# A change to a kernel

A Trainium2 kernel in raw Bass. Each change is traced through the code before it is run; then its result is given, and at the end why.

## The inputs

From the reference program:

~~~python
D_MODEL = 1024
BATCH = 1
SEQ = 512
DEPTH = 1
DEC_BATCH = 8
DEC_SEQ = 1
PAST_LEN = 2048
PAGE_SIZE = 128
HEAD_DIM = 64
MIX_WIDTH = D_MODEL
SGU_GROUPS = (MIX_WIDTH // 2) // HEAD_DIM
ATT_HEADS = (MIX_WIDTH // 2) // HEAD_DIM
SGU_WIDTH = SGU_GROUPS * HEAD_DIM
ATT_WIDTH = ATT_HEADS * HEAD_DIM
PROJ_COLS = 2 * SGU_WIDTH + 3 * ATT_WIDTH
CHUNK = 128
BLOCK = 128
DILATED_PATTERNS = ((128, 1), (512, 4), (2048, 16))
MAX_WINDOW = 2048
ROPE_THETA = 10000.0
N_EXPERT_GROUPS = 4
EXPERTS_PER_GROUP = 8
N_EXPERTS = N_EXPERT_GROUPS * EXPERTS_PER_GROUP
EXPERT_TOP_K = 2
D_EXPERT = 128
EPS = 1e-6
kernel_name = "hybrid_sgu_dilated_attn_hmoe_step"
_drawn_inputs = setup_inputs
def setup_inputs(seed: int = 0) -> dict:
    key = jax.random.key(seed)
    ks = jax.random.split(key, 20)
    f32 = jnp.float32
    nrm = lambda k, shape, scale: jax.random.normal(k, shape, f32) * scale
    buf = min(MAX_WINDOW, PAST_LEN)
    return {
        "x_prompt": nrm(ks[0], (BATCH, SEQ, D_MODEL), 1.0),
        "x_sample": nrm(ks[1], (DEC_BATCH, DEC_SEQ, D_MODEL), 1.0),
        "cache_win_k": nrm(ks[2], (DEPTH, DEC_BATCH, buf, ATT_HEADS, HEAD_DIM), 1.0),
        "cache_win_v": nrm(ks[3], (DEPTH, DEC_BATCH, buf, ATT_HEADS, HEAD_DIM), 1.0),
        "ln1_g": 1.0 + nrm(ks[4], (DEPTH, D_MODEL), 0.02),
        "w_in": nrm(ks[5], (DEPTH, D_MODEL, PROJ_COLS), D_MODEL ** -0.5),
        "sgu_norm_g": 1.0 + nrm(ks[6], (DEPTH, SGU_GROUPS, HEAD_DIM), 0.02),
        "sgu_w": nrm(ks[7], (DEPTH, SGU_GROUPS, CHUNK, CHUNK), CHUNK ** -0.5),
        "sgu_b": 1.0 + nrm(ks[8], (DEPTH, SGU_GROUPS, CHUNK), 0.02),
        "w_out": nrm(ks[9], (DEPTH, MIX_WIDTH, D_MODEL), MIX_WIDTH ** -0.5),
        "ln2_g": 1.0 + nrm(ks[10], (DEPTH, D_MODEL), 0.02),
        "w_router_group": nrm(ks[11], (DEPTH, D_MODEL, N_EXPERT_GROUPS), D_MODEL ** -0.5),
        "b_router_group": nrm(ks[12], (DEPTH, N_EXPERT_GROUPS), 0.01),
        "w_router_expert": nrm(ks[13], (DEPTH, D_MODEL, N_EXPERTS), D_MODEL ** -0.5),
        "b_router_expert": nrm(ks[14], (DEPTH, N_EXPERTS), 0.01),
        "w_gate": nrm(ks[15], (DEPTH, N_EXPERTS, D_MODEL, D_EXPERT), D_MODEL ** -0.5),
        "w_up": nrm(ks[16], (DEPTH, N_EXPERTS, D_MODEL, D_EXPERT), D_MODEL ** -0.5),
        "w_down": nrm(ks[17], (DEPTH, N_EXPERTS, D_EXPERT, D_MODEL), D_EXPERT ** -0.5),
        "lnf_g": 1.0 + nrm(ks[18], (D_MODEL,), 0.02),
    }
def setup_inputs(seed=0):
    import zlib
    import numpy as np
    out = dict(_drawn_inputs(seed))
    spreads = {}
    factors = {'sgu_norm_g': 2.786, 'ln2_g': 2.704, 'b_router_expert': 5.683, 'lnf_g': 2.908}
    for name, (base, spread) in spreads.items():
        noise = np.random.default_rng([zlib.crc32(name.encode()), seed]).standard_normal(out[name].shape)
        drawn = base * np.exp(spread * noise) if base else spread * noise
        out[name] = __import__('jax').numpy.asarray(drawn.astype(out[name].dtype))
    for name, factor in factors.items():
        out[name] = (out[name] * factor).astype(out[name].dtype)
    return out
~~~

## The kernel

This version passes the check below. Parts that the changes do not touch are left out, as marked.

~~~python
from contextlib import ExitStack
import numpy as np
import concourse.bass as bass
from concourse import mybir
F32 = mybir.dt.float32
I32 = mybir.dt.int32
F16 = mybir.dt.float16
ALU = mybir.AluOpType
ACT = mybir.ActivationFunctionType
AX = mybir.AxisListType.X
P = 128
D = 1024
KD = D // P
SEQ = 512
NS = 8
NT = SEQ // P + 1
HEADS, HD = 8, 64
W = HEADS * HD
# ... lines 19 to 27 left out
TOTAL = ROUNDS * PAIRS
# ... lines 29 to 33 left out
H_UP, W_UP = 16.0, 64.0
UNDO = 1.0 / (H_UP * W_UP)
PIECES = 4
# ... lines 37 to 41 left out
C_IOTA = C_LTRI + P
C_M100 = C_IOTA + TOTAL
# ... lines 44 to 49 left out
C_FOLD = C_BIND4 + NS
C_END = C_FOLD + NS
def rows_of(t):
    return P if t < NT - 1 else NS
def constants():
# ... lines 55 to 65 left out
    for t in range(NT):
# ... lines 67 to 71 left out
        c[:, at:at + HD] = np.concatenate([-np.sin(ang), np.sin(ang)], 1) * UNDO
    c[:, C_LTRI:C_LTRI + P] = r[:, None] < r[None, :]
    c[:, C_IOTA:C_IOTA + TOTAL] = np.arange(TOTAL)
    c[:, C_M100:C_M100 + EPG] = np.arange(EPG) - 100
# ... lines 76 to 83 left out
    for part in range(2):
        c[part * NS * HEADS + bh, C_HM + bh % HEADS] = 1
        c[part * NS * HEADS + bh, C_BIND + bh // HEADS] = 1
    c[bh // HEADS, C_BINDT + bh] = 1
    c[r, C_BIND4 + r // 64 * 4 + r % 32 // HEADS] = 1
    for b in range(NS):
        c[b::32, C_FOLD + b] = 1
# ... lines 91 to 97 stand in the diff
for _h in range(2):
    UNITS += [("out", 2 * t + _h) for t in range(3)] + [("part", _h)]
    UNITS += [("out", 2 * t + _h) for t in range(3, NT)]
UNIT = {u: n for n, u in enumerate(UNITS)}
BY_SCALAR = ("v", "u", "part")
GROUP_AT = {"u": 0, "va": W, "q": 2 * W, "k": 3 * W, "v": 4 * W}
W_ORDER = ["q", "k", "va", "v", "u"]
def evacuated(n):
    scalar = UNITS[n][0] in BY_SCALAR
    return scalar, sum((u[0] in BY_SCALAR) == scalar for u in UNITS[:n + 1])
TURNS = [("h", 2 * t + c) for t in ENTRY for c in range(2)]
# ... lines 109 to 111 left out
TURN_BANK = [n % 2 for n in range(TURNS.index(("sgu", 0)))] + [1] * (NT - 1)
TURN_BANK += [n % 2 for n in range(len(TURNS) - len(TURN_BANK))]
TURN = {u: n for n, u in enumerate(TURNS)}
# ... lines 115 to 142 left out
    for kind, t, part in fill_of(n):
        if kind in ("mix", "part") or kind in ("u", "v") and part == KD - 1:
# ... lines 145 to 150 left out
def build(nc, x_prompt, x_sample, cache_k, cache_v, ln1_g, w_in, sgu_g, sgu_wt, sgu_w, sgu_bt, sgu_b,
# ... lines 152 to 157 left out
    with ExitStack() as ctx:
        def sb(name, shape, dt=F32):
            return ctx.enter_context(nc.sbuf_tensor(name, shape, dt))
        def sem(name):
            return ctx.enter_context(nc.semaphore(name))
# ... lines 163 to 166 left out
        big = sb("big", [P, 4 * 6144])
        ident = sb("ident", [P, P])
        ones = sb("ones", [P, P], F16)
# ... lines 170 to 172 left out
        small = sb("small", [P, C_END - C_M100])
# ... lines 174 to 182 left out
        def cut(base, at, *shape):
            n = int(np.prod(shape))
            v = base[:, at:at + n]
            if len(shape) == 2:
                return v.rearrange("p (a b) -> p a b", a=shape[0])
            if len(shape) == 3:
                return v.rearrange("p (a b c) -> p a b c", a=shape[0], b=shape[1])
            return v
# ... lines 191 to 203 left out
        fold = small[:, C_FOLD - C_M100:C_END - C_M100]
        qT = cut(big, 0, 4, SEQ)
        kT = cut(big, 2048, 4, SEQ)
# ... lines 207 to 224 left out
        sin = cut(big, 23552 + NT * HD, NT, HD)
# ... lines 226 to 229 left out
        hT = hflat[:, :].bitcast(F16).rearrange("p (a k n) -> p a k n", a=2, k=KD)
        wg = wflat[:, :].bitcast(F16).rearrange("p (s a k n) -> p s a k n", s=2, a=2, k=KD)
# ... lines 232 to 240 left out
        rows = cut(big, 0, NT, 2, D)
        x_end, gain_end = cut(big, 12288, NT, D), big[:, 12288 + NT * D:12288 + (NT + 1) * D]
# ... lines 243 to 247 left out
        rtmp = cut(att, 0, W)
        vr = cut(vring, 0, 2, NPAT, W)
        h2n = cut(vring, 0, 2, D)
        x_rowsT = [h2T, cut(vring, 2048, KD, P)]
        x_sampleT = sT.rearrange("p a b -> p (a b)")[:, 0:KD * NS].rearrange("p (k b) -> p k b", k=KD)
# ... lines 253 to 258 stand in the diff
        def route(*shape):
            n = int(np.prod(shape))
            v = cut(att, at[0], *shape)
# ... lines 262 to 292 left out
        banks = [ctx.enter_context(nc.psum_tensor(f"bank{i}", [P, 512], F32)) for i in range(8)]
        acc, tp, sbk, ptb, ovb = banks[0:2], banks[2:4], banks[4:6], banks[6], banks[7]
        fin = ptb[:, 512 - 4 * NS:512]
        x_in = [sem(f"x_in{t}") for t in range(NT)]
        gain_in = sem("gain_in")
        ident_in, rope_in, mask_in, consts_in, gv_in, wt_in, wt_mask = [
            sem(n) for n in ("ident_in", "rope_in", "mask_in", "consts_in", "gv_in", "wt_in", "wt_masked")]
        w_loaded = [[sem(f"w_piece{i}_in_{place}") for i in range(PIECES)] for place in "ab"]
        kq_in = [sem(f"keys_and_q_in{i}") for i in range(2)]
        q_stored = sem("q_stored")
        v_in = [sem(f"v_in{i}") for i in range(2)]
        squares, h_ready = sem("squares"), sem("h_ready")
        tp_ready, tp_free_a, tp_free_d = sem("tp_ready"), sem("tp_free_scalar"), sem("tp_free_vector")
        turn_high, w_high, w_split, fin_high = sem("turn_high"), sem("w_high"), sem("w_split"), sem("fin_high")
        va_squared, va_sum, va_root = sem("va_squared"), sem("va_sum"), sem("va_root")
        acc_ready, free_d, free_a = sem("acc_ready"), sem("acc_free_vector"), sem("acc_free_scalar")
        q_ready, k_ready = sem("q_ready"), sem("k_ready")
        s_ready, masked_s, exp_done, p_scaled, p_turned, pt_copied, pv_done, att_high, att_low = [
            sem(n) for n in ("s_ready", "masked_s", "exp_done", "p_scaled", "p_turned", "pt_copied", "pv_done",
                             "att_high", "att_low")]
        ones_set, eps_set, rooted = sem("ones_set"), sem("eps_set"), sem("rooted")
        prods, sums = sem("prods"), sem("sums")
        self_s, st_ready, sall_ready, sexp, sp_ready, stb_ready, ptm_zeroed, ptm_ready, sample_pv, heads_masked, fin_ready, fin_copied = [
# ... lines 316 to 321 stand in the diff
        h2w = [sem(f"h2_written{t}") for t in range(NT)]
        dv, dv_more = sem("vector_step"), sem("vector_step_more_rounds")
        gexp_in, gexp, eexp_in, eexp = sem("gexp_in"), sem("gexp"), sem("eexp_in"), sem("eexp")
        picks, ranks, onehots, tabs, tab_ready, flag_ready, cnt_ready = [
            sem(n) for n in ("picks", "ranks", "onehots", "tabs", "tab_ready", "flag_ready", "cnt_ready")]
        zeroed = sem("zeroed")
        diags_set, rows_gated = sem("diags_set"), sem("rows_gated")
        gu_in = [sem(f"gate_up_in{i}") for i in range(SLOTS)]
        down_in = [sem(f"down_in{i}") for i in range(SLOTS)]
        gidx_copied, sidx_copied = sem("gidx_copied"), sem("sidx_copied")
        x_landed = [sem(f"x_landed{i}") for i in range(2)]
        y_landed = [sem(f"y_landed{i}") for i in range(2)]
        turned, xt_a, xt_d, gu_done, silu_done, hid_done, hid_turned, hid_copied, down_done, y_a, y_d = [
            sem(n) for n in ("turned", "x_copied_scalar", "x_copied_vector", "gate_up_done", "silu_done", "hid_done",
                             "hid_turned", "hid_copied", "down_done", "y_copied_scalar", "y_copied_vector")]
        out_k, out_v, out_s, y_out = sem("out_k"), sem("out_v"), sem("out_s"), sem("y_out")
        rows_in = [sem(f"rows_in{t}") for t in range(NT)]
        mixed, sq3, y_ready = sem("mixed"), sem("sq3"), sem("y_ready")
        x_stored, x_back, gain_back = sem("x_stored"), [sem(f"x_back{t}") for t in range(NT)], sem("gain_back")
# ... lines 341 to 348 left out
        def free_wait(eng, n):
            if n >= 2:
                scalar, count = evacuated(n - 2)
                eng.wait_ge(free_a if scalar else free_d, count)
        def left(eng, unit):
            scalar, count = evacuated(UNIT[unit])
            eng.wait_ge(free_a if scalar else free_d, count)
        def wait_turned_out(eng, unit):
            split, count = turned_out(TURN[unit])
            eng.wait_ge(tp_free_d if split else tp_free_a, count)
# ... lines 359 to 366 left out
        def _(sp):
            sp.dma_start(x[:, 0, :], xp[0]).then_inc(x_in[0], 16)
            sp.dma_start(x[:, 1, :], xp[1]).then_inc(x_in[1], 16)
            def load_w(n):
# ... lines 371 to 374 left out
                elif n >= 1:
                    sp.wait_ge(w_split, PIECES * n)
# ... lines 377 to 391 left out
            def load_v(n):
# ... lines 393 to 395 left out
                for p_, dil in enumerate(DILATIONS):
# ... lines 397 to 402 left out
            sp.dma_start(cos[:, :, :], const[:, C_ROPE:C_ROPE + NT * HD].rearrange("p (t n) -> p t n", t=NT)).then_inc(rope_in, 16)
            sp.dma_start(sin[:, :, :], const[:, C_ROPE + NT * HD:C_LTRI].rearrange("p (t n) -> p t n", t=NT)).then_inc(rope_in, 16)
            load_k(0)
            load_w(1)
            load_k(1)
            sp.dma_start(gvb, sgu_g.partition_broadcast(P)).then_inc(gv_in, 16)
# ... lines 409 to 415 stand in the diff
            sp.dma_start(rbias[:, :], b_router.partition_broadcast(P)).then_inc(consts_in, 16)
            sp.dma_start(bcol[:, :], sgu_bt).then_inc(consts_in, 16)
            sp.dma_start(w00[:, :], sgu_w.partition_broadcast(NS)).then_inc(consts_in, 16)
            sp.dma_start(b0[:, :], sgu_b.partition_broadcast(NS)).then_inc(consts_in, 16)
            sp.wait_ge(q_ready, ENTRY.index(NT - 1) + 1)
# ... lines 421 to 431 left out
            sp.wait_ge(w_split, 4 * PIECES)
# ... lines 433 to 445 left out
            sp.wait_ge(w_split, 7 * PIECES)
            def whole(j):
# ... lines 448 to 452 left out
            sp.wait_ge(acc_ready, UNIT[("mix", 3)] + 1)
# ... lines 454 to 463 left out
            sp.wait_ge(acc_ready, UNIT[("out", 2 * NT - 2)] + 1)
            gate_up_load(sp, 4, 1)
            down_load(sp, 4)
            for t in range(NT):
                left(sp, ("out", 2 * t + 1))
                sp.dma_start(dram_rows(x2_dram, t), x[0:rows_of(t), t, :]).then_inc(x_stored, 16)
            sp.wait_ge(acc_ready, UNIT[("out", 2 * NT - 1)] + 1)
# ... lines 471 to 501 left out
            for t in READ_ORDER:
                sp.dma_start(x_end[0:rows_of(t), t, :], dram_rows(x2_dram, t)).then_inc(x_back[t], 16)
# ... lines 504 to 506 left out
            for t in READ_ORDER:
                n = rows_of(t)
                for k in range(2):
                    at = k * ROWS + t * P
                    sp.dma_start(rows[0:n, t, k], y2_dram[at:at + n, :]).then_inc(rows_in[t], 16)
            for i, t in enumerate(LAST_ORDER):
                sp.wait_ge(y_ready, i + 1)
                sp.dma_start(yp[t] if t < NT - 1 else ys, x_end[0:rows_of(t), t, :]).then_inc(y_out, 16)
            sp.wait_ge(y_out, 16 * NT)
        @block.gpsimd
        def _(pool):
            nc.gpsimd.memset(epsc[:], EPS).then_inc(eps_set, 1)
            nc.gpsimd.memset(ones[:], 1.0).then_inc(ones_set, 1)
# ... lines 520 to 526 stand in the diff
                pool.wait_ge(kq_in[b % 2], 64 * (b // 2 + 1))
                if b >= 1:
                    pool.wait_ge(sums, b)
                nc.gpsimd.tensor_tensor(
                    prod[:, :, :], kring[:, b % 2],
                    qb[:, b % 2, :].unsqueeze(1).to_broadcast([P, NPAT, W]), ALU.mult).then_inc(prods, 1)
# ... lines 533 to 537 left out
            pool.wait_ge(va_ready, NT)
# ... lines 539 to 542 left out
            for t in range(NT):
                pool.wait_ge(h2_ready, t + 1)
                pool.dma_start(h2_dram[t * P:t * P + rows_of(t), :], h2n[0:rows_of(t), t % 2, :]).then_inc(h2w[t], 16)
            pool.wait_ge(acc_ready, UNIT[("out", 2 * NT - 1)] + 1)
# ... lines 547 to 551 left out
            def gather(n, b, first=False):
                if not first:
                    pool.wait_ge(turned, n - 1)
                index = tab[:, n:n + 1] if isinstance(n, int) else idxg[:, b:b + 1]
                if not isinstance(n, int):
                    nc.gpsimd.tensor_copy(index, tab[:, bass.ds(n, 1)]).then_inc(gidx_copied, 1)
# ... lines 558 to 562 left out
            def scatter(n, b):
                index = tab[:, n + TOTAL:n + TOTAL + 1] if isinstance(n, int) else idxs[:, b:b + 1]
                if not isinstance(n, int):
                    nc.gpsimd.tensor_copy(index, tab[:, bass.ds(n + TOTAL, 1)]).then_inc(sidx_copied, 1)
# ... lines 567 to 590 left out
                    work(base)
            for s_, n_ in ((out_k, 32), (out_v, 32), (out_s, 16)):
                pool.wait_ge(s_, n_)
        @block.scalar
# ... lines 595 to 600 stand in the diff
                act.wait_ge(tp_ready, n + 1)
                src = tp[TURN_BANK[n]][:, 0:4 * m].rearrange("p (c m) -> p c m", c=4)
                nc.scalar.activation(dst, src, ACT.Copy).then_inc(tp_free_a, 1)
            def turn_split(unit, dst):
                n = TURN[unit]
                m = dst.shape[-1]
                act.wait_ge(tp_ready, n + 1)
                src = tp[TURN_BANK[n]][:, 0:4 * m].rearrange("p (c m) -> p c m", c=4)
                nc.scalar.activation(dst, src, ACT.Copy, scale=H_UP).then_inc(turn_high, 1)
            def split_high(n, i):
# ... lines 611 to 618 stand in the diff
                return slice(t * P, t * P + rows_of(t))
            def root(sem_, count, v):
                act.wait_ge(sem_, count)
                nc.scalar.activation(v, v, ACT.Sqrt, bias=epsc[0:v.shape[0], :]).then_inc(rooted, 1)
            act.wait_ge(eps_set, 1)
            nc.scalar.activation(stat[:, 71:72], epsc[:, :], ACT.Sqrt)
            def square(t):
                act.wait_ge(x_in[t], 16)
                at = ENTRY.index(t)
                if at >= 2:
                    act.wait_ge(tp_ready, 2 * (at - 1))
                n = rows_of(t)
# ... lines 631 to 633 left out
            def turn_h(t):
                for c in range(2):
                    turn_split(("h", 2 * t + c), hT[:, 0, 4 * c:4 * c + 4, cols(t)])
            square(ENTRY[0])
            square(ENTRY[1])
            split_high(0, 0)
            turn_h(ENTRY[0])
            for i in range(1, PIECES):
                split_high(0, i)
            square(ENTRY[2])
            turn_h(ENTRY[1])
            square(ENTRY[3])
# ... lines 646 to 651 stand in the diff
            for t in range(NT - 1):
                turn(("q", t), qT[:, :, cols(t)])
            def copy_unit(unit, dst):
                n = UNIT[unit]
                act.wait_ge(acc_ready, n + 1)
                nc.scalar.activation(dst, acc[n % 2][0:dst.shape[0], 0:W], ACT.Copy, scale=UNDO).then_inc(free_a, 1)
# ... lines 658 to 677 stand in the diff
                width = P * (TASKS[n][0] + 1)
                act.wait_ge(masked_s, n + 1)
                rows = sp_sb[:, n % 4, 0:width]
                nc.scalar.activation(rows, rows, ACT.Exp, scale=-1.0,
                                     bias=negm[:, n:n + 1], accum_out=den[:, n:n + 1]).then_inc(exp_done, 1)
            def copy_pt(n):
# ... lines 684 to 687 left out
                nc.scalar.activation(pt_sb[:, n % 2, 0:width], ptb[:, 0:width], ACT.Copy).then_inc(pt_copied, 1)
            def high_att(t):
                act.wait_ge(pv_done, 4 * (t + 1))
                nc.scalar.activation(attT[:, 0, :, cols(t)], ovb[:, :].rearrange("p (c m) -> p c m", c=4), ACT.Copy,
                                     scale=H_UP).then_inc(att_high, 1)
            def turn_head(kind, t):
                act.wait_ge(acc_ready, UNIT[("u", t)] + 1)
                turn_split((kind, t), hT[:, 0, 0:4, cols(t)])
            def copy_part(half):
                n = UNIT[("part", half)]
                act.wait_ge(acc_ready, n + 1)
                nc.scalar.activation(partial[half], acc[n % 2][:, :], ACT.Copy).then_inc(free_a, 1)
# ... lines 700 to 724 left out
            nc.scalar.activation(hT[:, 0, 4:8, cols(NT - 1)], fin.rearrange("p (c b) -> p c b", c=4),
                                 ACT.Copy, scale=H_UP).then_inc(fin_high, 1)
# ... lines 727 to 731 left out
            def square2(t, half):
# ... lines 733 to 735 left out
                if t > 0:
                    act.wait_ge(sq2, NT * half + t)
# ... lines 738 to 744 left out
            def turn_x2(t, c):
# ... lines 746 to 750 left out
                elif t == 0:
                    act.wait_ge(acc_ready, UNIT[("mix", 3)] + 1)
# ... lines 753 to 755 left out
            def scale_h2(t):
# ... lines 757 to 759 left out
                rows = h2n[0:n, t % 2, :]
                nc.scalar.activation(rows, rows, ACT.Copy, scale=stat[0:n, 16 + t:17 + t]).then_inc(h2_ready, 1)
# ... lines 762 to 787 left out
            def copy_x(n, b):
                act.wait_ge(turned, n + 1)
                nc.scalar.activation(xT[:, b, 0:4, :], sbk[0][:, :].rearrange("p (k c) -> p k c", k=4),
                                     ACT.Copy).then_inc(xt_a, 1)
            def silu(n, b):
                act.wait_ge(gu_done, n + 1)
                nc.scalar.activation(sg[:, b], (ptb, ovb)[b][:, 0:FE], ACT.Silu).then_inc(silu_done, 1)
            def copy_hidden(n, b):
                act.wait_ge(hid_turned, n + 1)
                nc.scalar.activation(hidT[:, b], (ptb, ovb)[b][:, 2 * FE:2 * FE + P], ACT.Copy).then_inc(hid_copied, 1)
            def copy_y(n, b, first=False):
# ... lines 799 to 801 left out
                nc.scalar.activation(yrow[:, b, 0:512], (acc, tp)[b][0][:, :], ACT.Copy).then_inc(y_a, 1)
# ... lines 803 to 825 left out
        def _(dve):
            steps = {dv: 0, dv_more: 0}
            def step(ins, chain=dv):
                steps[chain] += 1
                ins.then_inc(chain, 1)
                dve.wait_ge(chain, steps[chain])
            V = nc.vector
            def low(unit, dst):
# ... lines 834 to 836 left out
                src = tp[TURN_BANK[n]][:, 0:4 * m].rearrange("p (c m) -> p c m", c=4)
                V.scalar_tensor_tensor(out=dst[:, 1], in0=src, scalar=H_UP, in1=dst[:, 0],
                                       op0=ALU.mult, op1=ALU.subtract).then_inc(tp_free_d, 1)
            def cols(t):
                return slice(t * P, t * P + rows_of(t))
            def low_h(t):
                for c in range(2):
                    low(("h", 2 * t + c), hT[:, :, 4 * c:4 * c + 4, cols(t)])
            def split_low(n, i):
                dve.wait_ge(w_high, PIECES * n + i + 1)
                V.scalar_tensor_tensor(out=wg[:, n % 2, 1, 2 * i:2 * i + 2, :], in0=pieces(n)[i], scalar=W_UP,
                                       in1=wg[:, n % 2, 0, 2 * i:2 * i + 2, :],
                                       op0=ALU.mult, op1=ALU.subtract).then_inc(w_split, 1)
            dve.wait_ge(gain_in, 16)
            def norm(t):
                n, at = rows_of(t), ENTRY.index(t)
                dve.wait_ge(rooted, at + 1)
                step(V.reciprocal(stat[0:n, 5 + t:6 + t], stat[0:n, t:t + 1]))
# ... lines 855 to 877 stand in the diff
                dve.wait_ge(prods, b + 1)
                V.tensor_reduce(sT[:, :, b * HEADS:(b + 1) * HEADS],
                                prod[:, :, :].rearrange("p a (h n) -> p a h n", h=HEADS), AX, ALU.add).then_inc(sums, 1)
            norm(ENTRY[0])
            norm(ENTRY[1])
            low_h(ENTRY[0])
            for i in range(PIECES):
                split_low(0, i)
            low_h(ENTRY[1])
            norm(ENTRY[2])
            norm(ENTRY[3])
            dve.wait_ge(rope_in, 32)
            rope("q", ENTRY[0])
            low_h(ENTRY[2])
# ... lines 892 to 899 stand in the diff
            rope("q", ENTRY[4])
            sum_prod(0)
            for t in range(NT):
                rope("k", t)
                if t < PIECES:
# ... lines 905 to 912 stand in the diff
                V.tensor_reduce(stat[0:NS, 32:40], pr.rearrange("p (h n) -> p h n", h=HEADS), AX, ALU.add).then_inc(self_s, 1)
            def add_mask(n):
                i, h = TASKS[n]
# ... lines 916 to 919 left out
                V.tensor_tensor_reduce(out=sp_sb[:, n % 4, 0:width], in0=sbk[n % 2][:, 0:width],
                                       in1=mask[:, (3 - i) * P:4 * P], scale=-SCALE, scalar=3.0e38,
                                       op0=ALU.add, op1=ALU.min, accum_out=negm[:, n:n + 1]).then_inc(masked_s, 1)
            def scale_p(n):
# ... lines 924 to 926 left out
                rows = sp_sb[:, n % 4, 0:width]
                V.tensor_scalar(rows, rows, den[:, n:n + 1], None, ALU.mult).then_inc(p_scaled, 1)
            def low_att(t):
                dve.wait_ge(att_high, t + 1)
                V.scalar_tensor_tensor(out=attT[:, 1, :, cols(t)], in0=ovb[:, :].rearrange("p (c m) -> p c m", c=4),
# ... lines 932 to 949 stand in the diff
                va(t)
                if t < PIECES:
                    split_low(3, t)
                if t < 3:
                    sum_prod(5 + t)
                if t == 0:
                    own_scores()
                elif t == 1:
# ... lines 958 to 961 left out
            def g8(v):
                return v.unsqueeze(2).to_broadcast([v.shape[0], HEADS, HD])
# ... lines 964 to 966 left out
            def sample_scores():
                dve.wait_ge(st_ready, 1)
                dve.wait_ge(va_ready, NT)
# ... lines 970 to 981 left out
            def sample_columns():
# ... lines 983 to 987 left out
                V.tensor_copy(own, tp[1][0:NS, NPAT * R:(NPAT + 1) * R]).then_inc(ptm_ready, 1)
            def mix(j):
                u = UNIT[("mix", j)]
                dve.wait_ge(acc_ready, u + 1)
                for g in range(2):
                    cols_ = slice((2 * j + g) * HD, (2 * j + g + 1) * HD)
                    src = acc[u % 2][:, g * 256:(g + 1) * 256].rearrange("p (t n) -> p t n", t=4)
                    last = V.scalar_tensor_tensor(out=uu[:, 0:4, cols_], in0=src,
                                                  scalar=bcol[:, 2 * j + g:2 * j + g + 1], in1=uu[:, 0:4, cols_],
                                                  op0=ALU.add, op1=ALU.mult)
                last.then_inc(free_d, 1)
# ... lines 999 to 1005 left out
            for n in range(len(TASKS)):
# ... lines 1007 to 1016 left out
                    scale_p(n + 2)
                if n in SPLIT_AFTER:
                    split_low(*SPLIT_AFTER[n])
# ... lines 1020 to 1026 stand in the diff
                    V.tensor_tensor(wr[:, :, :], wr[:, :, :], gcol[:, :].unsqueeze(2).to_broadcast([P, KD, NG + NE]),
                                    ALU.mult).then_inc(wr_scaled, 1)
                    sample_scores()
                if n == 7:
# ... lines 1031 to 1039 left out
            V.tensor_tensor(h8(masked), h8(tp[0][:, :]), g8(hm2), ALU.mult).then_inc(heads_masked, 1)
            low_att(NT - 2)
            dve.wait_ge(fin_high, 1)
            V.scalar_tensor_tensor(out=hT[:, 1, 4:8, cols(NT - 1)], in0=fin.rearrange("p (c b) -> p c b", c=4),
                                   scalar=H_UP, in1=hT[:, 0, 4:8, cols(NT - 1)],
# ... lines 1045 to 1048 left out
            def add_out(t, half):
                n, u = rows_of(t), UNIT[("out", 2 * t + half)]
                dve.wait_ge(acc_ready, u + 1)
                xh = x[0:n, t, half * 512:(half + 1) * 512]
                V.scalar_tensor_tensor(out=xh, in0=acc[u % 2][0:n, :], scalar=UNDO, in1=xh,
                                       op0=ALU.mult, op1=ALU.add).then_inc(free_d, 1)
# ... lines 1055 to 1156 left out
            def table(part, a, b, bank):
                m = b - a
                dve.wait_ge(tabs, part + 1)
# ... lines 1160 to 1196 left out
            def copy_x(n, b):
                dve.wait_ge(turned, n + 1)
                V.tensor_copy(xT[:, b, 4:8, :], sbk[1][:, :].rearrange("p (k c) -> p k c", k=4)).then_inc(xt_d, 1)
            def hidden(n, b):
                dve.wait_ge(silu_done, n + 1)
                V.tensor_tensor(hid[:, b], (ptb, ovb)[b][:, FE:2 * FE], sg[:, b], ALU.mult).then_inc(hid_done, 1)
            def copy_y(n, b, first=False):
# ... lines 1204 to 1206 left out
                V.tensor_copy(yrow[:, b, 512:1024], (acc, tp)[b][1][:, :]).then_inc(y_d, 1)
# ... lines 1208 to 1256 left out
        def _(pe):
            T = nc.tensor
            def turns(unit, parts):
                n = TURN[unit]
                bank = TURN_BANK[n]
# ... lines 1262 to 1271 left out
            def turn_h(t):
                at = ENTRY.index(t)
                pe.wait_ge(h_ready, at + 1)
                for c in range(2):
                    turns(("h", 2 * t + c), quarter(hbuf[0:rows_of(t), at % 2, :], c * 512))
            def project(unit):
                kind, t = unit
                wait_turned_out(pe, ("h", 2 * t + 1))
                free_wait(pe, UNIT[unit])
                for k in range(KD):
                    if k % 2 == 0:
                        pe.wait_ge(w_split, PIECES * W_ORDER.index(kind) + k // 2 + 1)
                    part_of(unit, k)
            def three_passes(out, tokens, k, place, columns, rows=None):
                for high_low, part in ((0, 0), (0, 1), (1, 0)):
                    ins = T.matmul(out, (hT if rows is None else rows)[:, high_low, k if rows is None else k - 4, tokens],
                                   wg[:, place, part, k, columns],
                                   start=k == 0 and high_low + part == 0, stop=k == KD - 1 and high_low == 1)
                return ins
            def part_of(unit, k):
                kind, t = unit
                u, n = UNIT[unit], rows_of(t)
                ins = three_passes(acc[u % 2][0:n, 0:W], slice(t * P, t * P + n), k, W_ORDER.index(kind) % 2, slice(0, W))
                if k == KD - 1:
                    ins.then_inc(acc_ready, 1)
# ... lines 1297 to 1316 stand in the diff
                    wait_turned_out(pe, ("k", NT - 2))
                else:
                    pe.wait_ge(masked_s, 2 * c)
                for odd in range(2):
                    r = slice(64 * odd, 64 * odd + 64)
                    T.matmul(sbk[odd][:, 0:P * (i + 1)], qT[r, chunk, i * P:(i + 1) * P],
                             kT[r, chunk, 0:P * (i + 1)], start=True, stop=True).then_inc(s_ready, 1)
            def turn_p(n):
# ... lines 1325 to 1327 left out
                for j in range(TASKS[n][0] + 1):
                    ins = T.transpose(ptb[:, j * P:(j + 1) * P], sp_sb[:, n % 4, j * P:(j + 1) * P], ident[:, :])
                ins.then_inc(p_turned, 1)
            def pv(c):
# ... lines 1332 to 1337 left out
                for j in range(i + 1):
                    for odd in range(2):
                        h = 2 * chunk + odd
                        ins = T.matmul(ovb[64 * odd:64 * odd + 64, chunk * P:(chunk + 1) * P],
                                       vv[:, j, h * HD:(h + 1) * HD], pt_sb[:, odd, j * P:(j + 1) * P],
                                       start=j == 0, stop=j == i)
                ins.then_inc(pv_done, 1)
            R = NS * HEADS
# ... lines 1346 to 1352 stand in the diff
            def turn_probs():
                pe.wait_ge(sp_ready, 1)
                for p_ in range(NPAT):
                    T.transpose(tp[1][:, p_ * R:(p_ + 1) * R], sall[:, p_ * P:(p_ + 1) * P], ident[0:R, 0:R])
                T.matmul(tp[1][0:NS, NPAT * R:(NPAT + 1) * R], bind, diag, start=True, stop=True).then_inc(stb_ready, 1)
            def sample_values(n):
# ... lines 1359 to 1363 left out
                for p_ in range(NPAT):
                    for g in range(2):
                        rows = 32 * (2 * g + (n + p_) % 2)
                        ins = T.matmul(tp[0][rows:rows + 32, :], ptm[:, p_, g, 32 * n:32 * n + 32], vr[:, g, p_, :],
                                       start=n == 0 and p_ < 2, stop=n == 3 and p_ > 0)
                if n == 0:
                    for g in range(2):
                        ins = T.matmul(tp[0][64 * g:64 * g + 32, :], own[:, 32 * g:32 * g + 32], vv[0:NS, NT - 1, :],
                                       start=False, stop=False)
                ins.then_inc(sample_pv, 1)
            def mix(j):
                u = UNIT[("mix", j)]
                free_wait(pe, u)
                if j == 0:
                    pe.wait_ge(wt_mask, 1)
                    pe.wait_ge(va_ready, NT)
                for g in range(2):
                    ins = T.matmul(acc[u % 2][:, g * 256:(g + 1) * 256], wt[:, 2 * j + g, :],
                                   vn[:, 0:4, (2 * j + g) * HD:(2 * j + g + 1) * HD], start=True, stop=True)
                ins.then_inc(acc_ready, 1)
            def quarters(what, group):
# ... lines 1385 to 1397 stand in the diff
                left(pe, ("part", what))
                T.matmul(acc[u % 2][0:NS, :], fold, partial[what], start=True, stop=True).then_inc(acc_ready, 1)
            def fill(kind, t, part):
                if kind == "part":
# ... lines 1402 to 1408 stand in the diff
                    sample_values(t)
                    return
                if kind == "mix":
                    mix(t)
                    return
                if part == 0:
                    free_wait(pe, UNIT[(kind, t)])
                    pe.wait_ge(w_split, PIECES * (W_ORDER.index(kind) + 1))
                part_of((kind, t), part)
# ... lines 1418 to 1430 stand in the diff
                if n % 2 == 1 and n + 3 < len(TASKS):
                    scores((n + 3) // 2)
                for piece in fill_of(n):
                    fill(*piece)
# ... lines 1435 to 1442 left out
            def router(t, half):
                n = rows_of(t)
                src = x_rowsT[t % 2] if t < NT - 1 else x_sampleT
                wait_turned_out(pe, ("h2", 2 * t + half))
                if t == 0:
                    pe.wait_ge(fin_copied, 1)
                elif t == 1:
# ... lines 1450 to 1460 left out
            def project_out(t, half):
# ... lines 1462 to 1464 left out
                pe.wait_ge(w_split, PIECES * (6 + half))
# ... lines 1466 to 1470 left out
                ins.then_inc(acc_ready, 1)
# ... lines 1472 to 1530 left out
            def table_sums(part, a, b):
                m = b - a
                for kt in range(2 * NT):
                    n = rows_of(kt % NT)
                    pe.wait_ge(onehots, kt + 1 if part == 0 else 2 * NT + 1)
# ... lines 1536 to 1559 left out
            def turn_hidden(n, b):
                pe.wait_ge(hid_done, n + 1)
                T.transpose((ptb, ovb)[b][:, 2 * FE:2 * FE + P], hid[:, b], ident[:, :]).then_inc(hid_turned, 1)
# ... lines 1563 to 1645 left out
~~~

## The check

Each version is built for the chip and then run in the instruction-level simulator with its race detector on. The run must end, and the outputs must be finite and agree with the reference within bounds. A version can fail by a data race, a semaphore race, a deadlock, NaN or inf, wrong values, a read of memory that it has not written, or a refusal by the build. The simulator fills memory that was never written with NaN and refuses most reads of bytes that still belong to an earlier tile.

## Change 1, to the kernel above

~~~diff
--- before.py
+++ after.py
@@ -91,7 +91,8 @@
     return c
 TILES = range(NT)
 ENTRY = [0, 1, NT - 1, 2, 3]
-UNITS = [("q", t) for t in ENTRY] + [(_kind, t) for _kind in ("k", "va") for t in TILES]
+UNITS = [(_kind, t) for _kind in ("q", "k", "va") for t in range(NT - 1)]
+ENTRY_PARTS = ["q", "k", "va"]
 UNITS += [("v", t) for t in range(NT - 1)] + [("part", "v"), ("u", 0), ("v", NT - 1)]
 UNITS += [("u", t) for t in range(1, NT - 1)] + [("part", "u")]
 UNITS += [("mix", j) for j in range(4)] + [("u", NT - 1)]
@@ -253,6 +254,7 @@
         wt = h2T
         gate_diag = cut(gv, 0, 2, 2, P)
         gvb = gv[:, 0:W]
+        entry_partial = cut(big, 20992, 512)
         partial = {"v": cut(big, 13440, 512), "u": cut(big, 13440, 512), 0: gv[:, 0:512], 1: gv[:, 0:512]}
         sall = gv[0:NS * HEADS, 0:NPAT * P + 1]
         at = [0]
@@ -316,6 +318,8 @@
             sem(n) for n in ("self_s", "st_ready", "sall_ready", "sexp", "sp_ready", "stb_ready", "ptm_zeroed", "ptm_ready",
                              "sample_pv", "heads_masked", "fin_ready", "fin_copied")]
         va_ready, sgu_s_ready = sem("va_ready"), sem("sgu_s_ready")
+        sample_part, sample_part_copied, sample_sum, small_in = [
+            sem(n) for n in ("sample_part", "sample_part_copied", "sample_sum", "small_in")]
         sq2, h2_ready, r_done = sem("sq2"), sem("h2_ready"), sem("router_done")
         gcol_in, wr_scaled, half_ms, times_gain = [sem(n) for n in ("gcol_in", "wr_scaled", "half_ms", "times_gain")]
         rms_inverse, logits_done = sem("rms_inverse"), sem("logits_done")
@@ -409,7 +413,6 @@
             sp.dma_start(mask, const[:, C_MASK:C_MASK + 4 * P]).then_inc(mask_in, 16)
             sp.dma_start(ltri[:, :], const[:, C_LTRI:C_LTRI + P]).then_inc(consts_in, 16)
             sp.dma_start(iota[:, :], const[:, C_IOTA:C_IOTA + TOTAL]).then_inc(consts_in, 16)
-            sp.dma_start(small[:, :], const[:, C_M100:C_END]).then_inc(consts_in, 16)
             by_chunk = w_router.rearrange("p k n -> (p k) n").rearrange("(c p) n -> p c n", p=P)
             sp.dma_start(wr[:, :, :], by_chunk).then_inc(consts_in, 16)
             sp.dma_start(gcol[:, :], ln2_g.rearrange("(c p) -> p c", p=P), allow_slow_non_contiguous=True).then_inc(gcol_in, 16)
@@ -520,7 +523,7 @@
             kp = k_prompt.rearrange("a b (t p) h d -> (a b p) t (h d)", p=P)
             vp = v_prompt.rearrange("a b (t p) h d -> (a b p) t (h d)", p=P)
             for b in range(NS):
-                if b == 5:
+                if b == 6:
                     pool.wait_ge(k_ready, NT)
                     pool.dma_start(kp, kn[:, 0:4, :]).then_inc(out_k, 16)
                     pool.dma_start(k_sample.rearrange("a b t h d -> (a b t) (h d)"), kn[0:NS, 4, :]).then_inc(out_k, 16)
@@ -595,6 +598,7 @@
         def _(act):
             act.dma_start(gain[:, :], ln1_g.partition_broadcast(P)).then_inc(gain_in, 16)
             act.dma_start(ident[:, :], const[:, C_IDENT:C_IDENT + P]).then_inc(ident_in, 16)
+            act.dma_start(small[:, :], const[:, C_M100:C_END]).then_inc(small_in, 16)
             def turn(unit, dst):
                 n = TURN[unit]
                 m = dst.shape[-1]
@@ -611,8 +615,9 @@
                 act.wait_ge(w_loaded[n // 4][i], 16 * (n % 4 + 1))
                 if n >= 2 and i == 0:
                     kind = W_ORDER[n - 2]
-                    last = ("part", kind) if kind in ("v", "u") else (kind, ENTRY[-1] if kind == "q" else NT - 1)
-                    act.wait_ge(acc_ready, UNIT[last] + 1)
+                    act.wait_ge(acc_ready, UNIT[("part", kind) if kind in ("v", "u") else (kind, NT - 2)] + 1)
+                    if kind in ENTRY_PARTS:
+                        act.wait_ge(sample_part, ENTRY_PARTS.index(kind) + 1)
                 nc.scalar.activation(wg[:, n % 2, 0, 2 * i:2 * i + 2, :], pieces(n)[i], ACT.Copy,
                                      scale=W_UP).then_inc(w_high, 1)
             def cols(t):
@@ -646,6 +651,12 @@
             turn_h(ENTRY[2])
             square(ENTRY[4])
             turn_h(ENTRY[3])
+            def copy_entry_part(kind):
+                n = ENTRY_PARTS.index(kind)
+                act.wait_ge(sample_part, n + 1)
+                nc.scalar.activation(entry_partial, (ovb if kind == "va" else sbk[0])[:, :],
+                                     ACT.Copy).then_inc(sample_part_copied, 1)
+            copy_entry_part("q")
             turn_h(ENTRY[4])
             for i in range(PIECES):
                 split_high(1, i)
@@ -658,20 +669,31 @@
             split_high(2, 0)
             for t in range(NT - 2):
                 split_high(2, t + 1)
-                turn(("k", t), kT[:, :, cols(t)])
-            turn(("k", NT - 2), kT[:, :, cols(NT - 2)])
+                if t == 1:
+                    copy_entry_part("k")
+                if t < 2:
+                    turn(("k", t), kT[:, :, cols(t)])
             def va(t):
-                n, rows = UNIT[("va", t)], rows_of(t)
-                act.wait_ge(acc_ready, n + 1)
+                rows = rows_of(t)
+                if t < NT - 1:
+                    act.wait_ge(acc_ready, UNIT[("va", t)] + 1)
+                    z = acc[UNIT[("va", t)] % 2][0:rows, 0:W]
+                else:
+                    act.wait_ge(sample_sum, 3)
+                    z = tp[0][0:rows, 0:W]
                 if t >= 1:
                     act.wait_ge(va_sum, t)
-                z = acc[n % 2][0:rows, 0:W]
                 nc.scalar.activation(sqt[0:rows], z, ACT.Square, scale=UNDO * HD ** -0.5).then_inc(va_squared, 1)
                 act.wait_ge(va_sum, t + 1)
                 r8 = stat[0:rows, 48:56]
                 nc.scalar.activation(r8, r8, ACT.Sqrt, bias=epsc[0:rows, :]).then_inc(va_root, 1)
             for t in range(NT):
+                if t == NT - 2:
+                    copy_entry_part("va")
                 va(t)
+                if t == 0:
+                    turn(("k", 2), kT[:, :, cols(2)])
+                    turn(("k", 3), kT[:, :, cols(3)])
                 if t < PIECES:
                     split_high(3, t)
             def exps(n):
@@ -855,23 +877,31 @@
                 V.scalar_tensor_tensor(out=hbuf[0:n, at % 2, :], in0=x[0:n, t, :], scalar=stat[0:n, 5 + t:6 + t],
                                        in1=gain[0:n, :], op0=ALU.mult, op1=ALU.mult).then_inc(h_ready, 1)
             def rope(kind, t):
-                u = UNIT[(kind, t)]
                 n = rows_of(t)
+                whole = t < NT - 1
+                bank = acc[UNIT[(kind, t)] % 2] if whole else ovb
                 dst = kn[0:n, t] if kind == "k" else (qn[0:n, t % 2] if t < NT - 1 else qs[0:n])
-                z = acc[u % 2][0:n, 0:W].rearrange("p (h n) -> p h n", h=HEADS)
+                z = bank[0:n, 0:W].rearrange("p (h n) -> p h n", h=HEADS)
                 d3 = dst.rearrange("p (h n) -> p h n", h=HEADS)
                 turned_half = ptb[0:n, 0:W]
                 t3 = turned_half.rearrange("p (h n) -> p h n", h=HEADS)
                 half = HD // 2
                 def tb(table, a, b):
                     return table[0:n, t, a:b].unsqueeze(1).to_broadcast([n, HEADS, b - a])
-                dve.wait_ge(acc_ready, u + 1)
+                if whole:
+                    dve.wait_ge(acc_ready, UNIT[(kind, t)] + 1)
+                else:
+                    dve.wait_ge(sample_sum, ENTRY_PARTS.index(kind) + 1)
                 if kind == "q" and 2 <= t < NT - 1:
                     dve.wait_ge(tp_ready, TURN[("q", t - 2)] + 1)
                 V.tensor_tensor(d3, z, tb(cos, 0, HD), ALU.mult)
                 V.tensor_tensor(t3[:, :, 0:half], z[:, :, half:HD], tb(sin, 0, half), ALU.mult)
-                V.tensor_tensor(t3[:, :, half:HD], z[:, :, 0:half], tb(sin, half, HD), ALU.mult).then_inc(free_d, 1)
-                dve.wait_ge(free_d, evacuated(u)[1])
+                ins = V.tensor_tensor(t3[:, :, half:HD], z[:, :, 0:half], tb(sin, half, HD), ALU.mult)
+                if whole:
+                    ins.then_inc(free_d, 1)
+                    dve.wait_ge(free_d, evacuated(UNIT[(kind, t)])[1])
+                else:
+                    step(ins)
                 V.tensor_tensor(dst, dst, turned_half, ALU.add).then_inc(q_ready if kind == "q" else k_ready, 1)
                 dve.wait_ge(q_ready if kind == "q" else k_ready, (ENTRY.index(t) if kind == "q" else t) + 1)
             def sum_prod(b):
@@ -892,8 +922,8 @@
             norm(ENTRY[4])
             rope("q", ENTRY[1])
             low_h(ENTRY[3])
+            rope("q", ENTRY[2])
             low_h(ENTRY[4])
-            rope("q", ENTRY[2])
             for i in range(PIECES):
                 split_low(1, i)
             rope("q", ENTRY[3])
@@ -905,8 +935,7 @@
                     split_low(2, t)
                 if t < 3:
                     sum_prod(1 + t)
-                elif t == NT - 1:
-                    sum_prod(4)
+            sum_prod(4)
             def own_scores():
                 pr = rtmp[0:NS]
                 step(V.tensor_tensor(pr, qs[0:NS], kn[0:NS, 4], ALU.mult))
@@ -932,18 +961,23 @@
                                        scalar=H_UP, in1=attT[:, 0, :, cols(t)],
                                        op0=ALU.mult, op1=ALU.subtract).then_inc(att_low, 1)
             def va(t):
-                n, u = rows_of(t), UNIT[("va", t)]
-                z, inverse_times = [bank[0:n, 0:W] for bank in (acc[u % 2], ptb)]
+                n, whole = rows_of(t), t < NT - 1
+                z = (acc[UNIT[("va", t)] % 2] if whole else tp[0])[0:n, 0:W]
+                inverse_times = ptb[0:n, 0:W]
                 r8, y8 = stat[0:n, 48:56], stat[0:n, 56:64]
                 dve.wait_ge(va_squared, t + 1)
                 V.tensor_reduce(r8, sqt[0:n].rearrange("p (h n) -> p h n", h=HEADS), AX, ALU.add).then_inc(va_sum, 1)
                 dve.wait_ge(va_root, t + 1)
                 step(V.reciprocal(y8, r8))
-                V.scalar_tensor_tensor(out=inverse_times.rearrange("p (h n) -> p h n", h=HEADS),
-                                       in0=z.rearrange("p (h n) -> p h n", h=HEADS), scalar=UNDO,
-                                       in1=y8.unsqueeze(2).to_broadcast([n, HEADS, HD]),
-                                       op0=ALU.mult, op1=ALU.mult).then_inc(free_d, 1)
-                dve.wait_ge(free_d, evacuated(u)[1])
+                ins = V.scalar_tensor_tensor(out=inverse_times.rearrange("p (h n) -> p h n", h=HEADS),
+                                             in0=z.rearrange("p (h n) -> p h n", h=HEADS), scalar=UNDO,
+                                             in1=y8.unsqueeze(2).to_broadcast([n, HEADS, HD]),
+                                             op0=ALU.mult, op1=ALU.mult)
+                if whole:
+                    ins.then_inc(free_d, 1)
+                    dve.wait_ge(free_d, evacuated(UNIT[("va", t)])[1])
+                else:
+                    step(ins)
                 V.tensor_tensor(vn[0:n, t], inverse_times, gvb[0:n], ALU.mult).then_inc(va_ready, 1)
             dve.wait_ge(gv_in, 16)
             for t in range(NT):
@@ -1020,7 +1054,8 @@
                 if n in TURN_AFTER:
                     low_head(*TURN_AFTER[n])
                 if n == 5:
-                    dve.wait_ge(consts_in, 128)
+                    dve.wait_ge(consts_in, 112)
+                    dve.wait_ge(small_in, 16)
                     V.tensor_copy(before_h, ltri[:, :])
                     V.tensor_copy(iota_h, iota[:, 0:P])
                     dve.wait_ge(gcol_in, 16)
@@ -1297,20 +1332,60 @@
             def turn_qk(kind, t):
                 pe.wait_ge(q_ready if kind == "q" else k_ready, (ENTRY.index(t) if kind == "q" else t) + 1)
                 turns((kind, t), quarter(qn[:, t % 2] if kind == "q" else kn[:, t]))
+            def by_quarters(out, group):
+                for i, (high_low, part) in enumerate(((0, 0), (0, 1), (1, 0))):
+                    for j in range(2):
+                        for g in range(4):
+                            ins = T.matmul(out[32 * g:32 * g + NS, :], hT[:, high_low, 2 * g + j, SEQ:SEQ + NS],
+                                           wg[:, group % 2, part, 2 * g + j, :],
+                                           start=i == 0 and j == 0, stop=i == 2 and j == 1)
+                return ins
+            def entry_part(kind):
+                n = ENTRY_PARTS.index(kind)
+                pe.wait_ge(w_split, PIECES * (W_ORDER.index(kind) + 1))
+                if kind == "q":
+                    wait_turned_out(pe, ("h", 2 * NT - 1))
+                if kind == "va":
+                    pe.wait_ge(k_ready, NT)
+                by_quarters(ovb if kind == "va" else sbk[0], n).then_inc(sample_part, 1)
+            def entry_sum(kind):
+                n = ENTRY_PARTS.index(kind)
+                pe.wait_ge(sample_part_copied, n + 1)
+                if kind == "q":
+                    pe.wait_ge(small_in, 16)
+                elif kind == "k":
+                    pe.wait_ge(q_ready, NT)
+                else:
+                    wait_turned_out(pe, ("k", NT - 2))
+                T.matmul((tp[0] if kind == "va" else ovb)[0:NS, :], fold, entry_partial,
+                         start=True, stop=True).then_inc(sample_sum, 1)
+            pe.wait_ge(ones_set, 1)
+            for c in range(4):
+                for bank in (sbk[0], ovb):
+                    T.matmul(bank[:, c * P:(c + 1) * P], ones[:, :], ones[:, :], start=True, stop=True)
             turn_h(ENTRY[0])
             turn_h(ENTRY[1])
-            for i, t in enumerate(ENTRY):
-                project(("q", t))
-                if i + 2 < NT:
-                    turn_h(ENTRY[i + 2])
-                if i >= 2:
-                    turn_qk("q", i - 2)
+            project(("q", 0))
+            turn_h(ENTRY[2])
+            project(("q", 1))
+            turn_h(ENTRY[3])
+            entry_part("q")
+            entry_sum("q")
+            turn_h(ENTRY[4])
+            turn_qk("q", 0)
+            project(("q", 2))
+            turn_qk("q", 1)
+            project(("q", 3))
+            turn_qk("q", 2)
             project(("k", 0))
-            turn_qk("q", NT - 2)
+            turn_qk("q", 3)
             project(("k", 1))
-            for t in range(2, NT):
-                project(("k", t))
-                turn_qk("k", t - 2)
+            project(("k", 2))
+            turn_qk("k", 0)
+            entry_part("k")
+            project(("k", 3))
+            turn_qk("k", 1)
+            entry_sum("k")
             def scores(c):
                 i, chunk = TWOS[c]
                 if c == 0:
@@ -1346,7 +1421,7 @@
             def turn_scores():
                 pe.wait_ge(sums, NS)
                 pe.wait_ge(self_s, 1)
-                pe.wait_ge(consts_in, 128)
+                pe.wait_ge(va_ready, NT)
                 for p_ in range(NPAT):
                     T.transpose(tp[0][0:R, p_ * P:(p_ + 1) * P], sT[:, p_, :], ident[:, :])
                 T.matmul(tp[0][0:R, 384:392], bindT, stat[0:NS, 32:40], start=True, stop=True).then_inc(st_ready, 1)
@@ -1385,13 +1460,7 @@
                 u = UNIT[("part", what)]
                 free_wait(pe, u)
                 pe.wait_ge(w_split, PIECES * (group + 1))
-                for i, (high_low, part) in enumerate(((0, 0), (0, 1), (1, 0))):
-                    for j in range(2):
-                        for g in range(4):
-                            ins = T.matmul(acc[u % 2][32 * g:32 * g + NS, :], hT[:, high_low, 2 * g + j, SEQ:SEQ + NS],
-                                           wg[:, group % 2, part, 2 * g + j, :],
-                                           start=i == 0 and j == 0, stop=i == 2 and j == 1)
-                ins.then_inc(acc_ready, 1)
+                by_quarters(acc[u % 2], group).then_inc(acc_ready, 1)
             def quarters_sum(what, unit):
                 u = UNIT[unit]
                 free_wait(pe, u)
@@ -1402,7 +1471,7 @@
                     quarters(t, W_ORDER.index(t))
                     return
                 if kind == "sum":
-                    pe.wait_ge(consts_in, 128)
+                    pe.wait_ge(consts_in, 112)
                     quarters_sum(t, (t, NT - 1))
                     return
                 if kind == "pv":
@@ -1418,13 +1487,16 @@
             def turn_head(kind, t):
                 left(pe, ("mix", 3))
                 turns((kind, t), quarter(uu[:, t]))
-            for t in range(NT):
-                project(("va", t))
-                if t == 0:
-                    turn_qk("k", NT - 2)
-                    scores(0)
-                elif t == 2:
-                    scores(1)
+            project(("va", 0))
+            turn_qk("k", 2)
+            turn_qk("k", 3)
+            project(("va", 1))
+            scores(0)
+            project(("va", 2))
+            entry_part("va")
+            project(("va", 3))
+            scores(1)
+            entry_sum("va")
             project(("v", 0))
             for n in range(len(TASKS)):
                 turn_p(n)
~~~

### Trace

1. Hunks in order.
- UNITS loses the three t=4 entry units: 12 entry units instead of 15. ENTRY_PARTS is added.
- `entry_partial` is big columns 20992..21503.
- Four semaphores are added: sample_part, sample_part_copied, sample_sum, small_in.
- The `small` load moves from sync (consts_in) to the scalar queue (small_in).
- The GpSimd k store moves from b==5 to b==6.
- `split_high` gets a changed wait.
- Scalar gains `copy_entry_part`; its k turns and `va` are reordered; `va` t=4 reads tp[0].
- Vector `rope` and `va` at t=4 read ovb and tp[0]; the rope order shifts; `sum_prod(4)` leaves the loop.
- consts_in waits go from 128 to 112. `turn_scores` waits va_ready instead of consts_in.
- PE gains `by_quarters`, `entry_part`, `entry_sum`, a ones fill of sbk[0] and ovb, and a new sequence.

2. UNITS. Now q0..q3 = 0..3, k0..k3 = 4..7, va0..va3 = 8..11, v0 = 12. Vector increments free_d in `rope` only `if whole`. The rope order 0,1,4,2,3 gives q0,q1,q2,q3, so free_d = 1..4 as `evacuated` counts; k gives 5..8 and va 9..12. Unit n uses acc[n % 2], and `free_wait` looks at n-2. q_ready still counts by ENTRY.index: 0→1, 1→2, 4→3, 2→4, 3→5, matching the rope order. The bank parity of later units flips, but the printed accesses go through UNIT.

3. Constants. consts_in now receives ltri, iota, wr, rbias, bcol, w00, b0: 7*16 = 112, which the Vector and "sum" waits name. fold lies in `small`; PE waits small_in 16 in `entry_sum("q")`, before any fold use, and queue order covers `turn_scores` and `quarters_sum`. The old `turn_scores` wait covered bindT; where bindT is cut is not printed, though C_BINDT is written as a constant and only `small` is loaded after iota. Vector adds small_in at n==5.

4. Are unwritten PSUM rows read? `by_quarters` writes rows 32g..32g+7, while the copy reads all 128 rows. The fill `T.matmul(bank[:, c * P:(c + 1) * P], ones, ones, start=True, stop=True)` covers columns 0..511 of sbk[0] and ovb after ones_set. Rows 8..31 of each quadrant hold 128.0, finite, and fold has zeros there (`c[b::32, C_FOLD + b] = 1`, b<8). va reads ovb, filled too. The fp16 ones are a legal operand pair.

5. Accumulation flags. start is set at i=0, j=0 for each g, so each of four quadrants gets one first matmul, and j=1 and later passes accumulate. The Trainium skill's PSUM page states the first matmul clears bits per bank and quadrant, so the four groups are independent. Group indices 0,1,2 mod 2 equal the wg places of q, k, va in W_ORDER.

6. ovb hand-over. PE `entry_sum("q")` writes ovb[0:8]; Vector `rope("q",4)` waits sample_sum 1. `entry_sum("k")` overwrites after `pe.wait_ge(q_ready, NT)`, so the rope's reads are past. `rope("k",4)` waits 2. `entry_part("va")` waits k_ready 5 before writing ovb. Its Scalar copy follows sample_part 3, and `pv` comes on PE after `entry_sum("va")` has waited sample_part_copied 3. No two engines meet in ovb.

7. sbk[0] and entry_partial. `entry_part("k")` follows PE's wait on copied 1; `scores(0)` follows copied 2. The second copy writes entry_partial after sample_part 2, incremented by a matmul later than `entry_sum("q")`; the TensorE page has matmuls complete in program order, so that read is finished. The third copy stands likewise after `entry_sum("k")`.

8. What else lives in 20992..21503? Lines 207 to 224 are left out. The printed cut above it is sin, at 23552 + 320; x_end reaches there only at the end. No printed line places another live tile there, so nothing decides against it.

9. tp[0]. `entry_sum("va")` does `wait_turned_out(pe, ("k", NT - 2))`. The k turns are Scalar-evacuated in order, k3 after k2, so both banks are clear. Scalar reads tp[0] after sample_sum 3; Vector reads after va_squared and va_root, then `step(ins)`, then va_ready. `turn_scores` waits va_ready 5 before rewriting tp[0].

10. Weight slots. `split_high(2,0)` waits acc_ready 4 and sample_part 1; n=3 waits acc_ready 8 and sample_part 2; n=4 waits 12 and 3. `entry_part` and the last projection are both covered. n=5,6 keep the part waits.

11. Deadlock, q phase. PE: h0, h1, q0, h(4), q1, h(2), `entry_part("q")` waiting h9 turned low. Vector reaches `low_h(ENTRY[2])` before `rope("q",1)`. Scalar reaches `copy_entry_part("q")` after `turn_h(ENTRY[3])`, which PE already issued. Then `entry_sum`, rope 4, `low_h(ENTRY[4])`, with PE's `turn_h(ENTRY[4])` issued after the sum and Scalar's after the copy. No cycle.

12. k phase. Scalar: split(2,0), split(2,1), k0 turn, split(2,2), copy k, k1 turn, split(2,3). PE: k0,q3,k1,k2, turn k0, `entry_part("k")`, k3, turn k1, `entry_sum("k")`. Vector's `split_low(2,2)` needs split(2,2), ahead of the copy; `split_low(2,3)` needs turn k1, after k3 on PE and needing k_ready 2. `rope("k",4)` needs sample_sum 2, which needs neither. Clear.

13. va phase. PE: va0, turn k2, k3, va1, scores(0), va2, part, va3, scores(1), sum. Scalar's k2 and k3 turns come after va(0), which needs only acc_ready 9 and Vector's va(0). scores(0) waits the k3 evacuation: fed. va3 needs va1 freed, fed by Vector va(1). scores(1) needs masked_s 2; its Vector position is partly in lines 958 to 961. Formerly scores(1) preceded va3, so those masks cannot need va(3); scores(0) now needs only va1 projected. va(4) waits the sum, last on PE. Turn order on PE is the same TURNS order.

14. Remaining. b==6 on GpSimd waits k_ready 5; sums 6 comes from Vector's va loop, after all k ropes. `sum_prod(4)` runs at the same place as before. Each Vector instruction has one PSUM tensor input: z with a table or y8, then ptb with dst or gvb. Scale is consistent: Copy without UNDO, then rope tables and va apply UNDO once.

15. Forecast: no printed line fails. The riskiest new access is ovb being shared by two sums and one part; `pe.wait_ge(q_ready, NT)` and `pe.wait_ge(k_ready, NT)` close it. The residual doubt is the unseen neighbour of columns 20992..21503, whose failure would be a data race or wrong values.

Verdict before the run: it passes the check (chance of passing: 73 in 100).

### Result

The version passed the check. It also gave the right result on a Trainium2 chip.

## Why change 1 passed

A near version read memory that it had not written, or went out of bounds:

~~~text
RuntimeError: Attempt to read data for psum tensor bank4 (id: 5) accessed memory that's partially uninitialized
~~~

From that version to this one:

~~~diff
--- before.py
+++ after.py
@@ -1360,4 +1360,8 @@
                 T.matmul((tp[0] if kind == "va" else ovb)[0:NS, :], fold, entry_partial,
                          start=True, stop=True).then_inc(sample_sum, 1)
+            pe.wait_ge(ones_set, 1)
+            for c in range(4):
+                for bank in (sbk[0], ovb):
+                    T.matmul(bank[:, c * P:(c + 1) * P], ones[:, :], ones[:, :], start=True, stop=True)
             turn_h(ENTRY[0])
             turn_h(ENTRY[1])
~~~

The easiest place to break was the full-bank read of a bank only partly written. `by_quarters` writes `out[32 * g:32 * g + NS, :]`, which is 8 rows in each of four quadrants, 32 of 128. `copy_entry_part` then reads `(ovb if kind == "va" else sbk[0])[:, :]`, all 128 rows, into `entry_partial`. The lines that keep it right are the PE loop after `pe.wait_ge(ones_set, 1)`: `T.matmul(bank[:, c * P:(c + 1) * P], ones[:, :], ones[:, :], start=True, stop=True)`. With c = 0..3 it covers columns 0..511 on all 128 partitions of `sbk[0]` and `ovb`, so the other rows hold 128.0.

The near version lacks only these lines. `sbk` is `banks[4:6]`, so bank4 in its message is `sbk[0]`. The message does not name the instruction; likely it is the copy for "q", the first full read of that bank. A later failure at `ovb` was not run.

The filled rows do no harm: `c[b::32, C_FOLD + b] = 1` puts ones only at rows b, b+32, b+64 and b+96 for b below 8, provided the array starts at zero, a line left out.

The rule that an unwritten read is refused comes from the check and the message.

The trace in hindsight. The forecast was right, and step 4 decided it: unwritten rows, the ones fill, and the zeros in `fold`.

Step 8 is false in "x_end reaches there only at the end": `x_end` is columns 12288..17407 and `gain_end` ends at 18431, so neither reaches 20992.

Step 3 is false in "only `small` is loaded after iota": on the sync queue `wr`, `rbias`, `bcol`, `w00` and `b0` follow iota, and `small` now loads on the scalar queue.

Steps 3, 8, 9 and 13 rested partly on left-out lines: the cut of `bindT`, the neighbours of columns 20992..21503, the body behind `turned_out` and the TURNS order, and the Vector code around scores. The result settles these doubts for the runs made, including the race doubt left open in step 8.

To carry over. When a change writes a few rows per quadrant of a PSUM bank and then copies the whole bank, check that some earlier instruction wrote every row and column read, and that the filler meets zeros in the later matmul.
